# A change to a kernel

A Trainium2 kernel in Tile. Each change is traced through the code before it is run; then its result is given, and at the end why.

## The inputs

From the reference program:

~~~python
D_MODEL = 1024
BATCH = 1
SEQ = 512
DEPTH = 2
HEAD_DIM = 64
DIL_PAIRS = ((128, 1), (512, 4), (2048, 16))
N_DIL_GROUPS = len(DIL_PAIRS)
DIL_HEADS_PER_GROUP = 4
DIL_HEADS = N_DIL_GROUPS * DIL_HEADS_PER_GROUP
SB_HEADS = 4
DIL_WIDTH = DIL_HEADS * HEAD_DIM
SB_WIDTH = SB_HEADS * HEAD_DIM
DIL_OUT_WIDTH = DIL_HEADS_PER_GROUP * HEAD_DIM
N_BRANCHES = 2
IN_COLS = 3 * DIL_WIDTH + 3 * SB_WIDTH + N_BRANCHES * D_MODEL
D_FF = 2816
CONV_WIDTH = 3
ROPE_THETA = 500000.0
ROPE_DIM = HEAD_DIM // 4
Q_BLOCK = 128
NORM_EPS = 1e-5
MAX_POS_OFFSET = 4096
MASK_VALUE = -1e30
kernel_name = "hybrid_dilated_stickbreaking_convffn"
_drawn_inputs = setup_inputs
def setup_inputs(seed: int = 0) -> dict:
    key = jax.random.key(seed)
    ks = jax.random.split(key, 16)
    f32 = jnp.float32
    nrm = lambda k, shape, s: jax.random.normal(k, shape, f32) * s
    x = jax.random.normal(ks[0], (BATCH, SEQ, D_MODEL), f32)
    offset = jax.random.randint(ks[1], (BATCH, 1), 0, MAX_POS_OFFSET, dtype=jnp.int32)
    positions = offset + jnp.arange(SEQ, dtype=jnp.int32)[None, :]
    return {
        "x": x,
        "positions": positions,
        "norm_mix": 1.0 + nrm(ks[2], (DEPTH, D_MODEL), 0.05),
        "w_in": nrm(ks[3], (DEPTH, D_MODEL, IN_COLS), D_MODEL ** -0.5),
        "b_gate": nrm(ks[4], (DEPTH, N_BRANCHES * D_MODEL), 0.1),
        "w_proj_a": nrm(ks[5], (DEPTH, DIL_OUT_WIDTH, D_MODEL), DIL_OUT_WIDTH ** -0.5),
        "w_proj_b": nrm(ks[6], (DEPTH, SB_WIDTH, D_MODEL), SB_WIDTH ** -0.5),
        "w_out": nrm(ks[7], (DEPTH, D_MODEL, D_MODEL), D_MODEL ** -0.5),
        "norm_ffn": 1.0 + nrm(ks[8], (DEPTH, D_MODEL), 0.05),
        "w_up": nrm(ks[9], (DEPTH, D_MODEL, 2 * D_FF), D_MODEL ** -0.5),
        "conv_w": nrm(ks[10], (DEPTH, CONV_WIDTH, D_FF), CONV_WIDTH ** -0.5),
        "conv_b": nrm(ks[11], (DEPTH, D_FF), 0.02),
        "w_down": nrm(ks[12], (DEPTH, D_FF, D_MODEL), D_FF ** -0.5),
        "norm_final": 1.0 + nrm(ks[13], (D_MODEL,), 0.05),
    }
def setup_inputs(seed=0):
    import zlib
    import numpy as np
    out = dict(_drawn_inputs(seed))
    spreads = {}
    factors = {'b_gate': 2.758, 'conv_b': 4.159}
    for name, (base, spread) in spreads.items():
        noise = np.random.default_rng([zlib.crc32(name.encode()), seed]).standard_normal(out[name].shape)
        drawn = base * np.exp(spread * noise) if base else spread * noise
        out[name] = __import__('jax').numpy.asarray(drawn.astype(out[name].dtype))
    for name, factor in factors.items():
        out[name] = (out[name] * factor).astype(out[name].dtype)
    return out
~~~

## The kernel

This version passes the check below.

~~~python
import math
from contextlib import ExitStack, nullcontext
import numpy as np
import concourse.bass as bass
import concourse.tile as tile
from concourse import mybir
from concourse._compat import with_exitstack
F32 = mybir.dt.float32
F32R = mybir.dt.float32r
BF16 = mybir.dt.bfloat16
I32 = mybir.dt.int32
AF = mybir.ActivationFunctionType
ALU = mybir.AluOpType
AX = mybir.AxisListType
PSUM = bass.MemoryType.PSUM
L = 2
T = 512
D = 1024
KD = 8
FF = 2816
MF = 22
EPS = 1e-5
NEG = -1e30
GROUPS = (4, 4, 4, 4, 3, 3)
ND = 4
V_PAIRS = ((11, 6), (7, 8))
NRING = 12
NG = 12
NVT = 8
NB = 32
NRAW = 5
H = (slice(0, 256), slice(256, 512))
LNEXP = "natural_log_exp_and_others"
MIX_ORDER = (("gate", 2), ("gate", 0), ("gate", 1), ("gate", 3), ("p", 0), ("p", 1), ("out", 0), ("p", 2), ("out", 1),
             ("p", 3), ("out", 2), ("out", 3))
CONVS = {0: (0, 1, 2, 3), 1: (4, 5)}
RB_K = 5
SS_M, RB_M = 1, 7
NV = 120
MAGIC = 12582912.0
PI_LO = 3.1415925
C_ID, C_M0, C_M2, C_TRI, C_STR, C_INV, C_SGN = 0, 128, 384, 512, 640, 768, 769
C_N = 770
SHUF = [i + 8 if i % 16 < 8 else i - 8 for i in range(32)]
def ffn_order():
    out, prev, g0 = [], None, 0
    for n in GROUPS:
        for i in range(n):
            out.append(("up", g0, n, g0 + i))
            if prev:
                out += [("dn", *prev, c) for c in range(4 * i // n, 4 * (i + 1) // n)]
        prev, g0 = (g0, n), g0 + n
    return out + [("dn", *prev, c) for c in range(2)]
def weight_plan():
    plan = []
    c256 = lambda c: [(256 * c, 256 * c + 256)]
    v = [("in", range(KD), c256(a) + c256(b)) for a, b in V_PAIRS]
    plan.append(v[0])
    for c in (9, 10):
        plan.append(("in", range(KD), c256(c)))
    plan.append(v[1])
    for c in (0, 3, 1, 4, 2, 5):
        plan.append(("in", range(KD), c256(c)))
    for what, mp in MIX_ORDER:
        if what == "gate":
            plan.append(("in", range(KD), c256(12 + mp)))
            plan.append(("in", range(KD), c256(16 + mp)))
        elif what == "p":
            plan.append(("p", range(4), c256(mp)))
        else:
            plan.append(("out", range(2 * mp, 2 * mp + 2), c256(0) + c256(1)))
    for c in (2, 3):
        plan.append(("out", range(KD), c256(c)))
    for what, g0, n, c in ffn_order():
        if what == "up":
            plan.append(("up", range(KD), [(128 * c, 128 * c + 128), (FF + 128 * c, FF + 128 * c + 128)]))
        elif g0 + n < MF:
            plan.append(("dn", range(g0, g0 + n), c256(c)))
        else:
            plan.append(("dn", range(g0, g0 + n), [(512 * c, 512 * c + 512)]))
    return plan
def plan_cols(p):
    return len(p[1]) * sum(b - a for a, b in p[2])
def shape_constants():
    c = np.zeros((128, C_N), np.float32)
    p = np.arange(128)[:, None]
    f = np.arange(128)[None, :]
    c[:, C_ID:C_ID + 128] = p == f
    c[:, C_M0:C_M0 + 128] = np.where(f >= p, 0.0, NEG)
    c[:, C_M0 + 128:C_M0 + 256] = np.where(f <= p, 0.0, NEG)
    c[:, C_M2:C_M2 + 128] = np.where((f <= p) & (p % 4 == f % 4), 0.0, NEG)
    c[:, C_TRI:C_TRI + 128] = np.where(p >= f, -1.0, 0.0)
    c[:, C_STR:C_STR + 128] = np.where(p < f, 0.0, NEG)
    inv = [float.fromhex(h) for h in ("0x1.0p+0", "0x1.8d275ep-3", "0x1.34119p-5", "0x1.ddee9cp-8",
                                      "0x1.72ba44p-10", "0x1.1f91fp-12", "0x1.be2188p-15", "0x1.5a0f4ep-17")]
    for r in range(128):
        c[r, C_INV] = inv[r % 8]
        c[r, C_SGN] = -1.0 if r % 16 < 8 else 1.0
    return c
@with_exitstack
def trunk(ctx: ExitStack, tc: tile.TileContext, xt_d, pos_d, cst_d, vec_d, w_d, out_d):
    nc = tc.nc
    V, S, G, PE = nc.vector, nc.scalar, nc.gpsimd, nc.tensor
    one = ctx.enter_context(tc.tile_pool(name="one", bufs=1))
    wp = ctx.enter_context(tc.tile_pool(name="wp", bufs=3))
    sp = ctx.enter_context(tc.tile_pool(name="sp", bufs=1))
    tp = ctx.enter_context(tc.tile_pool(name="tp", bufs=2))
    dp = ctx.enter_context(tc.tile_pool(name="dp", bufs=1, space=bass.MemoryType.DRAM))
    pa = ctx.enter_context(tc.tile_pool(name="pa", bufs=4, space=PSUM))
    pt = ctx.enter_context(tc.tile_pool(name="pt", bufs=4, space=PSUM))
    cnt = [0]
    def nm(s):
        cnt[0] += 1
        return f"{s}_{cnt[0]}"
    def slot(name, dt=F32):
        return sp.tile([128, 512], dt, tag="g", name=nm(name), bufs=NG)
    def vslot(name, dt=F32):
        return sp.tile([128, 512], dt, tag="v", name=nm(name), bufs=NVT)
    def vslot_r(name):
        return vslot(name, F32R)
    def bslot(name, dt=F32):
        return sp.tile([128, 512], dt, tag="b", name=nm(name), bufs=NB)
    def bslot_r(name):
        return bslot(name, F32R)
    def scratch(name, dt=F32):
        return temp(name, dt, bufs=4, tag="S")
    def temp(name, dt=F32, bufs=None, shape=(128, 512), tag=None):
        return tp.tile(list(shape), dt, tag=tag or name, name=nm(name), bufs=bufs)
    def acc():
        return pa.tile([128, 512], F32, tag="acc", name=nm("acc"))
    def att(name):
        return pt.tile([128, 512], F32, tag="att", name=nm(name))
    cst = one.tile([128, C_N], F32, name="cst")
    vec = one.tile([128, L * NV + 8], F32, name="vec")
    nc.scalar.dma_start(vec, vec_d)
    pre = S.preload_act_table_set(LNEXP)
    x_dram = dp.tile([128, KD, T], F32, name="x_dram")
    def x_tiles():
        return [sp.tile([128, 2, T], F32, tag="x", name=nm("x"), bufs=4) for _ in range(4)]
    xp = x_tiles()
    x = [xp[k // 2][:, k % 2] for k in range(KD)]
    nc.sync.dma_start(xp[0][:, 0], xt_d[:, 0])
    ident = cst[:, C_ID:C_ID + 128]
    ones = one.tile([128, 128], F32, name="ones")
    V.memset(ones, 1.0)
    eps_t = one.tile([128, 1], F32, name="eps_t")
    V.memset(eps_t, EPS)
    half_pi = one.tile([128, 1], F32, name="half_pi")
    V.memset(half_pi, math.pi / 2)
    Ct = one.tile([128, T], F32, name="Ct")
    St = one.tile([128, T], F32, name="St")
    def rope_tables(after):
        pf = temp("pf", tag="s1")
        V.tensor_copy(pf[0:1], pos[0:1])
        ps = att("pos")
        PE.matmul(ps, ones[0:1], pf[0:1], start=True, stop=True)
        ang = temp("t1", tag="s1")
        V.tensor_scalar(ang, ps, cst[:, C_INV:C_INV + 1], None, op0=ALU.mult)
        kf = temp("t2", tag="ss")
        V.tensor_scalar(kf, ang, 1.0 / (2 * math.pi), MAGIC, op0=ALU.mult, op1=ALU.add)
        V.tensor_scalar(kf, kf, -MAGIC, None, op0=ALU.add)
        c1 = 6.28125
        c2 = float(np.float32(np.round((2 * math.pi - c1) * 2.0 ** 20) / 2.0 ** 20))
        c3 = 2 * math.pi - c1 - c2
        for c in (c1, c2, c3):
            V.scalar_tensor_tensor(ang, kf, -c, ang, op0=ALU.mult, op1=ALU.add)
        V.tensor_scalar(ang, ang, PI_LO, -PI_LO, op0=ALU.min, op1=ALU.max)
        ab = temp("t3", tag="ss")
        with tc.issue_after(after):
            S.activation(ab, ang, AF.Abs)
        S.activation(St, ang, AF.Sin)
        last = S.activation(Ct, ab, AF.Sin, bias=half_pi, scale=-1.0)
        V.tensor_scalar(St, St, cst[:, C_SGN:C_SGN + 1], None, op0=ALU.mult)
        return preload(last)
    def nat(ap):
        return ap.rearrange("p (i r) -> p r i", r=4)
    def per(ap):
        return ap.rearrange("p (r i) -> p r i", r=4)
    def norm_split(k, gcol, st):
        h, lo = bslot_r("xh"), bslot_r("xl")
        g = vec[:, gcol + k:gcol + k + 1]
        S.activation(h, x[k], AF.Copy, scale=g)
        V.scalar_tensor_tensor(lo, x[k], g, h.bitcast(F32), op0=ALU.mult, op1=ALU.subtract)
        st["x", k] = (h, lo)
    def slot_r(name):
        return slot(name, F32R)
    def sq_sum(k, st):
        a = st.setdefault("a", [])
        if k < 2:
            a.append(scratch("sqa"))
            S.activation(a[k], x[k], AF.Square)
        else:
            q = temp("sq", tag="ta")
            S.activation(q, x[k], AF.Square)
            (V if k % 2 else G).tensor_tensor(a[k % 2], a[k % 2], q, ALU.add)
    def preload(after):
        with tc.issue_after(after.ins):
            return S.preload_act_table_set(LNEXP)
    last_nv = [None]
    def r_cols(sums, n, pre):
        ps = att("ss")
        for i, a in enumerate(sums):
            for c in range(n):
                PE.matmul(ps[:, c:c + 1], a[:, 128 * c:128 * c + 128], ones[:, 0:1], start=i + c == 0,
                          stop=i == len(sums) - 1, skip_group_check=True)
        v, y, t = (temp(w, shape=(128, 8))[:, :n] for w in ("nv", "ny", "nt"))
        last_nv[0] = V.tensor_scalar(v, ps[:, :n], 1.0 / D, EPS, op0=ALU.mult, op1=ALU.add)
        with tc.issue_after(pre.ins):
            S.activation(y, v, AF.Ln)
        S.activation(y, y, AF.Exp, scale=-0.5)
        V.scalar_tensor_tensor(t, y, -0.5, v, op0=ALU.mult, op1=ALU.mult)
        V.tensor_tensor(t, t, y, ALU.mult)
        V.scalar_tensor_tensor(y, t, 1.5, y, op0=ALU.add, op1=ALU.mult)
        return y
    last_row, last_num, last_out = [None], [None], [None]
    last_b = []
    def r_rows(y, n):
        rp = att("rb")
        for b in range(n):
            last_row[0] = PE.transpose(rp[:, 128 * b:128 * b + 128], y[:, b:b + 1].to_broadcast([128, 128]), ident)
        return rp
    def rsq(st, pre):
        y = r_cols(st["a"], 4, pre)
        r = one.tile([128, T], F32, tag="rbc", name=nm("rbc"), bufs=1)
        rbc = S.activation(r, r_rows(y, 4), AF.Copy)
        return r, y, rbc
    wpos = [0]
    plan = weight_plan()
    offs = np.cumsum([0] + [plan_cols(p) for p in plan])
    def wraw(what, between=None):
        l, i = divmod(wpos[0], len(plan))
        wpos[0] += 1
        assert plan[i][0] == what
        n, out = plan_cols(plan[i]), []
        for c in range(0, n, 1024):
            e = min(n, c + 1024)
            raw = wp.tile([128, 1024], F32, tag="raw", name=nm("raw"), bufs=NRAW)
            o = int(offs[i]) + c
            if between and c == 0:
                nc.sync.dma_start(raw[:, :512], w_d[l, :, o:o + 512])
                between(0)
                nc.sync.dma_start(raw[:, 512:], w_d[l, :, o + 512:o + 1024])
            else:
                nc.sync.dma_start(raw[:, :e - c], w_d[l, :, o:o + e - c])
            if between:
                between(c // 1024 + 1)
            out += [raw[:, a:min(a + 512, e - c)] for a in range(0, e - c, 512)]
        return out, len(plan[i][1])
    def wsplit(src, n=512):
        hi = wp.tile([128, 512], F32R, tag="w", name=nm("hi"), bufs=NRING)
        lo = wp.tile([128, 512], F32R, tag="w", name=nm("lo"), bufs=NRING)
        S.activation(hi[:, :n], src, AF.Copy)
        V.tensor_tensor(lo[:, :n], src, hi[:, :n].bitcast(F32), ALU.subtract)
        return hi, lo
    def wchunk(what, raw=None):
        raw, nk = raw or wraw(what)
        parts = [wsplit(a, a.shape[1]) for a in raw]
        def get(m, k):
            i = m * nk + k
            return [t[:, i % 4 * 128:i % 4 * 128 + 128] for t in parts[i // 4]]
        return get
    def proj(ps, w, xs, m, k0=0, cols=slice(0, T), after=None):
        n = len(xs)
        ps = ps[:, cols]
        for k in range(n):
            h, lo = xs[k][0][:, cols], xs[k][1][:, cols]
            a, b = w(m, k0 + k)
            with tc.issue_after(after[0]) if after and k >= after[1] else nullcontext():
                PE.matmul(ps, a, h, start=k == 0, stop=False)
                PE.matmul(ps, a, lo, start=False, stop=False)
                last = PE.matmul(ps, b, h, start=False, stop=k == n - 1)
        return last
    def split(src, mk, name):
        h, lo = mk(name + "h"), mk(name + "l")
        S.activation(h, src, AF.Copy)
        V.tensor_tensor(lo, src, h.bitcast(F32), ALU.subtract)
        return h, lo
    def vproj(raw, xs, rt, evict, late=False):
        ps = [acc() for _ in range(4)]
        for k in range(KD):
            hi, lo = wsplit(raw[k])
            ops = [(b, k, x, w, x == 0 and w is hi) for x, w in ((0, hi), (1, hi), (0, lo)) for b in range(4)]
            if k == KD - 1 or late and k < 2:
                ops.sort(key=lambda o: o[0])
            if late and k == 0:
                held, ops = ops[9:], ops[:9]
            elif late and k == 1:
                ops = ops[:9] + held + ops[9:]
            for b, kk, x, w, first in ops:
                PE.matmul(ps[b], xs[kk][x][:, 128 * b:128 * b + 128], w, start=kk == 0 and first,
                          stop=kk == KD - 1 and x == 0 and not first)
        for b in range(4):
            S.activation(evict(b), ps[b], AF.Copy, scale=rt[:, b:b + 1])
    def by_residue(src, b, dst):
        for r in range(4):
            (nc.sync if r % 2 else nc.scalar).dma_start(dst[r][32 * b:32 * b + 32], src[r::4])
    def rope(q, k, perm):
        v = nat if perm else lambda a: a
        p = per if perm else lambda a: a
        parts = [(16 * (4 * a + 2 * i + j), o[i][64 * j:64 * j + 16]) for a, o in enumerate((q, k)) for i in range(2)
                 for j in range(2)]
        o, t = temp("rot", bufs=1), temp("rott", bufs=1)
        for c, src in parts:
            nc.sync.dma_start(o[c:c + 16], src)
        V.stream_shuffle(t, o, SHUF)
        V.tensor_tensor(p(t), p(t), v(St), ALU.mult)
        V.tensor_tensor(p(o), p(o), v(Ct), ALU.mult)
        V.tensor_tensor(o, o, t, ALU.add)
        for c, dst in parts:
            nc.sync.dma_start(dst, o[c:c + 16])
    def b_ops(hk, BT, eng=G):
        def pair(n, k, src, dst, c):
            hi, lo = dst[0][:, c], dst[1][:, c]
            S.activation(hi, src, AF.Copy)
            last_b.append(V.tensor_tensor(lo, src, hi.bitcast(F32), ALU.subtract))
            if n:
                BT[n, k] = hi, lo
        def plain(k):
            t = bslot_r("Bh"), bslot_r("Bl")
            pair(None, k, hs[k], t, slice(0, T))
            for j in range(2):
                BT[f"{1 + k // 4}{j + 1}", k % 4] = [a[:, H[j]] for a in t]
        tu = [temp("T", tag="s1") for _ in range(2)]
        hs = []
        for k in range(KD):
            hs.append(hk(k))
            if k < 4:
                if k % 2 == 0:
                    t = bslot_r("Bh"), bslot_r("Bl")
                pair("11", k, hs[k][:, H[0]], t, H[k % 2])
        q = {(i, j, k): hs[4 * i + k][:, H[j]] for i in range(2) for j in range(2) for k in range(4)}
        yield
        for n, d, a, b in (("1", (0, 0), (0, 1), (0, 0)), ("2", None, (1, 1), (0, 0)), ("3", (0, 1), (1, 1), (0, 1)),
                           ("4", None, (1, 0), None)):
            if n == "4":
                for k in range(4, KD):
                    plain(k)
            for k in range(4):
                if k % 2 == 0:
                    t = bslot_r("Bh"), bslot_r("Bl")
                t2 = tu[k // 2][:, H[k % 2]]
                o = q[(*d, k)] if d else t2
                eng.tensor_tensor(o, q[(*a, k)], q[(*b, k)] if b else t2, ALU.subtract)
                pair(n, k, o, t, H[k % 2])
            if n in ("2", "3"):
                yield
        yield
    def sprod(ps, w, BT, n, start):
        a, b = w
        for k in range(4):
            hi, lo = BT[n, k]
            c = slice(128 * k, 128 * k + 128)
            PE.matmul(ps, a[:, c], hi, start=start and k == 0, stop=False, skip_group_check=True)
            PE.matmul(ps, a[:, c], lo, start=False, stop=False, skip_group_check=True)
            PE.matmul(ps, b[:, c], hi, start=False, stop=k == 3, skip_group_check=True)
    def strassen(raw, BT, out, v=lambda a: a):
        a11, a12, a21, a22 = raw
        X, Y, Z, W = (acc()[:, 0:256] for _ in range(4))
        S1 = temp("ss")
        s1 = temp("s1")
        p1, U2 = s1[:, H[0]], s1[:, H[1]]
        G.tensor_tensor(S1, a21, a22, ALU.add)
        sprod(X, wsplit(a11), BT, "11", True)
        S.activation(p1, X, AF.Copy)
        G.tensor_tensor(a21, a11, a21, ALU.subtract)
        V.tensor_tensor(a11, S1, a11, ALU.subtract)
        sprod(Y, wsplit(a11), BT, "2", True)
        V.tensor_tensor(U2, Y, p1, ALU.add)
        sprod(Z, wsplit(S1), BT, "1", True)
        V.tensor_tensor(p1, Z, U2, ALU.add)
        sprod(W, wsplit(a21), BT, "3", True)
        V.tensor_tensor(out(1, 1), v(W), v(p1), ALU.add)
        sprod(X, wsplit(a12), BT, "21", False)
        last_out[0] = S.activation(out(0, 0), v(X), AF.Copy)
        G.tensor_tensor(a11, a12, a11, ALU.subtract)
        sprod(Z, wsplit(a11), BT, "22", False)
        V.tensor_tensor(out(0, 1), v(Z), v(U2), ALU.add)
        sprod(W, wsplit(a22), BT, "4", False)
        V.tensor_tensor(out(1, 0), v(W), v(U2), ALU.add)
    def bc(ap, n):
        return ap[:, None, :].to_broadcast([128, n, ap.shape[1]])
    def dil_unit(q, k, vv, us, kbs, mask, mst, dst, num):
        nu, nb = len(us), len(kbs) // len(us)
        W, n = nb * 128, 2 * nu
        u0 = us[0]
        nps = att("num").rearrange("p (n t) -> p n t", n=4)
        pTs = []
        pss = [att("qk") for _ in range(2)]
        for i in range(n):
            u, k0 = us[i // 2], kbs[i // 2 * nb] * 128
            for j in range(2):
                rows = slice(64 * j, 64 * j + 64)
                PE.matmul(pss[j][:, i * W:(i + 1) * W], q[i % 2][rows, u * 128:(u + 1) * 128], k[i % 2][rows, k0:k0 + W],
                          start=True, stop=True)
        for j in range(2):
            sc = scratch("sc")
            scv = sc[:, :n * W].rearrange("p (n w) -> p n w", n=n)
            V.scalar_tensor_tensor(scv, pss[j][:, :n * W].rearrange("p (n w) -> p n w", n=n), -0.125, bc(mask, n),
                                   op0=ALU.mult, op1=ALU.subtract)
            mj = mst[:, u0:u0 + nu, j::2]
            V.tensor_reduce(mj, scv.rearrange("p (a i) w -> p a i w", i=2), AX.X, ALU.min)
            ptp = att("pt").rearrange("p (n t) -> p n t", n=4)
            for i in range(n):
                h = 2 * (i % 2) + j
                S.activation(scv[:, i], scv[:, i], AF.Exp, bias=mst[:, us[i // 2], h:h + 1], scale=-1.0,
                             accum_out=dst[:, us[i // 2], h:h + 1])
                for b in range(nb):
                    PE.transpose(ptp[:, i * nb + b], scv[:, i, b * 128:(b + 1) * 128], ident)
            pT = temp("pT", shape=(128, 514), bufs=3, tag="au")[:, 0:512].rearrange("p (n t) -> p n t", n=4)
            S.activation(pT[:, :n * nb], ptp[:, :n * nb], AF.Copy)
            pTs.append(pT)
        for i in range(n):
            for b in range(nb):
                for j in range(2):
                    h = 2 * (i % 2) + j
                    PE.matmul(nps[64 * j:64 * j + 64, i], vv[kbs[i // 2 * nb + b]][:, h * 64:(h + 1) * 64],
                              pTs[j][:, i * nb + b], start=b == 0, stop=b == nb - 1, skip_group_check=True)
        for pr in range(2):
            last_num[0] = S.activation(num[pr][:, u0 * 128:(u0 + nu) * 128].rearrange("p (a t) -> p a t", a=nu),
                                       nps[:, pr:n:2], AF.Copy)
    def sb_pair(q, k, vv, pr):
        pv = att("pv")
        R = [None, None]
        Rs = [None, None]
        for i in (3, 2, 1, 0):
            n = T - 128 * i
            zs = []
            for j in range(2):
                r0 = 64 * j
                z = att("z")[:, :n]
                PE.matmul(z, k[pr][r0:r0 + 64, i * 128:(i + 1) * 128], q[pr][r0:r0 + 64, i * 128:], start=True,
                          stop=False, skip_group_check=True)
                zs.append(z)
            for j in range(2):
                PE.matmul(zs[j][:, :128], id_b, str_b, start=False, stop=False, skip_group_check=True)
            As = []
            for j in range(2):
                z = zs[j]
                e = temp("e", tag="ta")[:, :n]
                S.activation(e, z, AF.Abs)
                S.activation(e, e, AF.Exp, scale=-1.0)
                S.activation(e, e, AF.Ln, bias=1.0)
                s = scratch("sp")[:, :n]
                V.scalar_tensor_tensor(s, z, 0.0, e, op0=ALU.max, op1=ALU.add)
                sh, sl = slot_r("sh")[:, :n], slot_r("sl")[:, :n]
                S.activation(sh, s, AF.Copy)
                V.tensor_tensor(sl, s, sh.bitcast(F32), ALU.subtract)
                PE.matmul(z, tri, sh, start=False, stop=False, skip_group_check=True)
                PE.matmul(z, tri, sl, start=False, stop=i == 3, skip_group_check=True)
                if i < 3:
                    rh, rl = R[j]
                    PE.matmul(z[:, 128:], neg1, rh, start=False, stop=False, skip_group_check=True)
                    PE.matmul(z[:, 128:], neg1, rl, start=False, stop=True, skip_group_check=True)
                a = temp("A", tag="tb")[:, :n]
                S.activation(a, z, AF.Exp)
                As.append(a)
                if i == 3:
                    R[j] = (sh, sl)
                elif i:
                    G.tensor_tensor(s[:, 128:], s[:, 128:], Rs[j], ALU.add)
                    rh = temp("rh", F32R, shape=(128, 514), bufs=3, tag="au")[:, :n]
                    rl = slot_r("rl")[:, :n]
                    S.activation(rh, s, AF.Copy)
                    V.tensor_tensor(rl, s, rh.bitcast(F32), ALU.subtract)
                    R[j] = (rh, rl)
                Rs[j] = s
            for j in range(2):
                h = 2 * pr + j
                PE.matmul(pv[64 * j:64 * j + 64, i * 128:], vv[i][:, h * 64:(h + 1) * 64], As[j],
                          start=i == 3, stop=i == 0, skip_group_check=True)
        return split(pv, slot_r, "yb")
    vcol = lambda l: l * NV
    st = {}
    def load_x(i):
        if i == 0:
            nc.sync.dma_start(xp[0][:, 1], xt_d[:, 1])
        elif i < 4:
            nc.sync.dma_start(xp[i], xt_d[:, 2 * i:2 * i + 2])
    first = wraw("in", load_x)
    nc.sync.dma_start(cst, cst_d)
    pos = temp("pos", I32, tag="ss")
    nc.sync.dma_start(pos[0:1], pos_d)
    for k in range(KD):
        norm_split(k, vcol(0), st)
        sq_sum(k, st)
    tri = one.tile([128, 128], F32R, name="tri")
    V.tensor_copy(tri, cst[:, C_TRI:C_TRI + 128])
    neg1 = one.tile([128, 128], F32R, name="neg1")
    V.tensor_scalar(neg1, ones, -1.0, None, op0=ALU.mult)
    id_b = one.tile([128, 128], BF16, name="id_b")
    V.tensor_copy(id_b, ident)
    str_b = one.tile([128, 128], BF16, name="str_b")
    V.tensor_copy(str_b, cst[:, C_STR:C_STR + 128])
    def final_out(j, rp, tiles):
        for i in tiles:
            o = slot("o").rearrange("p (k t) -> p k t", k=2)
            V.tensor_tensor(o, xp[i][:, :, H[j]], rp[:, None, :].to_broadcast([128, 2, 256]), ALU.mult)
            (nc.sync if i % 2 else nc.scalar).dma_start(out_d[:, 2 * i:2 * i + 2, H[j]], o)
    for l in range(L):
        b0 = vcol(l)
        c_ffn, c_bg, c_cw, c_cb = b0 + 8, b0 + 16, b0 + 32, b0 + 98
        xs = [st["x", k] for k in range(KD)]
        r, rt, rbc = rsq(st, pre)
        va, vb = ([vslot("v") for _ in range(4)] for _ in range(2))
        vproj((first or wraw("in"))[0], xs, rt, lambda b: va[b])
        first = None
        def sb_qk(sc, late):
            w = wchunk("in")
            o = []
            for m in range(2):
                ps = acc()
                proj(ps, w, xs, m)
                t = slot("sbq")
                V.scalar_tensor_tensor(t, ps, sc, r, op0=ALU.mult, op1=ALU.mult)
                o.append(t)
            return o
        q = sb_qk(0.125, False)
        kk = sb_qk(1.0, True)
        stg = {}
        def stage(b):
            stg[b] = scratch("stg")
            return stg[b]
        vproj(wraw("in")[0], xs, rt, stage, True)
        for b in range(4):
            by_residue(stg[b], b, vb)
        vv = [t[:, 0:256] for t in va]
        if l == 0:
            rope_tables(rbc.ins)
        yb = [sb_pair(q, kk, vv, pr) for pr in range(2)]
        def hx(k):
            V.scalar_tensor_tensor(x[k], x[k], vec[:, b0 + k:b0 + k + 1], r, op0=ALU.mult, op1=ALU.mult)
            return x[k]
        BT = {}
        for _ in b_ops(hx, BT):
            pass
        gqk = {}
        gv = [[t[:, 256:512] for t in va]] + [[t[:, 256 * g:256 * g + 256] for t in vb] for g in range(2)]
        def group_qk(g, i):
            perm = g > 0
            if g < 2:
                o = sp.tile([128, 2, T], F32, tag="x", name=nm("qk"), bufs=4)
                o = [o[:, i] for i in range(2)]
            else:
                o = [bslot("qk") for _ in range(2)]
            if perm:
                strassen(wraw("in")[0], BT, lambda i, j: per(o[i])[:, :, 64 * j:64 * j + 64], nat)
            else:
                strassen(wraw("in")[0], BT, lambda i, j: o[i][:, H[j]])
            gqk[g, i] = o
            if i:
                rope(gqk[g, 0], o, perm)
        m0 = temp("m0", shape=(128, 4, 2, 4))
        ml = temp("ml", shape=(128, 3, 2, 16))
        mst, dst = ([m0[:, :, j]] + [ml[:, g, j].rearrange("p (a b) -> p a b", a=4) for g in (1, 2)] for j in range(2))
        num = [[slot("num") for _ in range(2)] for _ in range(3)]
        tri_m = cst[:, C_M0 + 128:C_M0 + 256]
        def units(g, us):
            a = (gqk[g, 0], gqk[g, 1], gv[g])
            o = (mst[g], dst[g], num[g])
            if g:
                dil_unit(*a, us, us, cst[:, C_M2:C_M2 + 128] if g == 2 else tri_m, *o)
            else:
                for u in us:
                    dil_unit(*a, (u,), (u - 1, u) if u else (0,), cst[:, C_M0:C_M0 + 256] if u else tri_m, *o)
        def first_stats():
            ps = att("tr0")
            for b in range(4):
                PE.transpose(ps[0:8, b * 128:(b + 1) * 128], m0[:, b].rearrange("p a b -> p (a b)"), ident)
            rows = scratch("rows")
            V.tensor_copy(per(rows[0:8]), nat(ps[0:8]))
            ps = att("tr1")
            for u in range(4):
                PE.transpose(ps[:, u * 8:(u + 1) * 8], rows[0:8, u * 128:(u + 1) * 128], ident[0:8, 0:8])
            for j in range(2):
                V.tensor_copy(ml[:, 0, j].rearrange("p (b h) -> p b h", b=4), ps[:, :32].rearrange("p (b j h) -> p b j h", b=4, j=2)[:, :, j])
        group_qk(0, 0)
        group_qk(0, 1)
        for g in range(3):
            units(g, (0, 1))
            if g < 2:
                group_qk(g + 1, 0)
            units(g, (2, 3))
            if g < 2:
                group_qk(g + 1, 1)
            if not g:
                first_stats()
        mn = temp("mx", shape=(128, 16))
        V.tensor_tensor(mn, ml[:, 0, 0], ml[:, 1, 0], ALU.min)
        V.tensor_tensor(mn, mn, ml[:, 2, 0], ALU.min)
        ex, wd = (temp(n, shape=(128, 3, 16)) for n in ("ex", "wd"))
        V.tensor_tensor(ex, mn[:, None, :].to_broadcast([128, 3, 16]), ml[:, :, 0], ALU.subtract)
        last_exp = S.activation(ex, ex, AF.Exp)
        V.tensor_tensor(wd, ex, ml[:, :, 1], ALU.mult)
        sm = temp("sm", shape=(128, 16))
        V.tensor_tensor(sm, wd[:, 0], wd[:, 1], ALU.add)
        V.tensor_tensor(sm, sm, wd[:, 2], ALU.add)
        V.reciprocal(sm, sm)
        V.tensor_tensor(ex, ex, sm[:, None, :].to_broadcast([128, 3, 16]), ALU.mult)
        ya = []
        for pr in range(2):
            a = slot("ya")
            for g in (1, 2, 0):
                ps = att("ub")
                e = scratch("uu")
                u4 = ex[:, g].rearrange("p (u h) -> p u h", h=4)[:, :, 2 * pr:2 * pr + 2]
                V.tensor_copy(e.rearrange("p (u h c) -> p u h c", u=4, h=2),
                              u4[:, :, :, None].to_broadcast([128, 4, 2, 64]))
                for u in range(4):
                    PE.transpose(ps[:, u * 128:(u + 1) * 128], e[:, u * 128:(u + 1) * 128], ident)
                n = num[g][pr]
                if g == 1:
                    V.tensor_tensor(a, ps, n, ALU.mult)
                else:
                    t = temp("t0", tag="ta")
                    if g == 2:
                        V.tensor_tensor(t, ps, n, ALU.mult)
                        V.tensor_tensor(a, a, t, ALU.add)
                    else:
                        V.tensor_tensor(per(t), per(ps), nat(n), ALU.mult)
                        b_ = temp("t1", tag="tb")
                        V.tensor_tensor(nat(b_), per(a), per(t), ALU.add)
            ya.append(split(b_, slot_r, "ya"))
        gts, mixed = {}, {}
        def gates(mp):
            if mp < 2:
                o = [sp.tile([128, 2, T], F32, tag="x", name=nm("gp"), bufs=4) for _ in range(2)]
                gt = [o[i // 2][:, i % 2] for i in range(4)]
            else:
                gt = [vslot("gp") if mp == 3 else sp.tile([128, 512], F32, tag="g0", name=nm("gp"), bufs=4) for _ in range(4)]
            for br in range(2):
                strassen(wraw("in")[0], BT, lambda i, j: gt[2 * br + i][:, H[j]])
            gts[mp] = gt
        def merge(mp):
            w, gt = wchunk("p"), gts[mp]
            for br, y in ((1, yb), (0, ya)):
                for j in range(2):
                    t = gt[2 * br + j]
                    c = c_bg + 8 * br + 2 * mp + j
                    with tc.issue_after(last_exp.ins), tc.issue_after((last_out if mp else last_num)[0].ins):
                        last = S.activation(t, t, AF.Sigmoid, bias=vec[:, c:c + 1])
                    ps = att("yp")
                    proj(ps, w, y, j, k0=2 * br)
                    V.tensor_tensor(t, ps, t, ALU.mult)
            for j in range(2):
                V.tensor_tensor(gt[j], gt[j], gt[2 + j], ALU.add)
                mixed[2 * mp + j] = split(gt[j], bslot_r, "mx")
            return last
        first4 = []
        def out_k(i):
            if not i:
                first4.extend(acc() for _ in range(4))
            raw = wraw("out")[0]
            for k in (2 * i, 2 * i + 1):
                a, b = wsplit(raw[k - 2 * i])
                h, lo = mixed[k]
                for m in range(4):
                    c = slice(128 * m, 128 * m + 128)
                    PE.matmul(first4[m], a[:, c], h, start=k == 0, stop=False)
                    PE.matmul(first4[m], a[:, c], lo, start=False, stop=False)
                    PE.matmul(first4[m], b[:, c], h, start=False, stop=k == KD - 1)
        for what, mp in MIX_ORDER:
            if what == "gate":
                gates(mp)
            elif what == "p":
                last_act = merge(mp)
            else:
                out_k(mp)
            if (what, mp) == ("p", 1):
                xp = x_tiles()
                for i in range(4):
                    nc.sync.dma_start(xp[i], (x_dram if l else xt_d)[:, 2 * i:2 * i + 2])
                    x[2 * i:2 * i + 2] = [xp[i][:, 0], xp[i][:, 1]]
        mixed = [mixed[k] for k in range(KD)]
        st = {}
        pre = preload(last_act)
        for m in range(KD):
            if m < 4:
                ps = first4[m]
            else:
                if m % 2 == 0:
                    w = wchunk("out")
                ps = acc()
                proj(ps, w, mixed, m % 2)
            V.tensor_tensor(x[m], ps, x[m], ALU.add)
            norm_split(m, c_ffn, st)
            sq_sum(m, st)
        xs = [st["x", k] for k in range(KD)]
        r, rt, rbc = rsq(st, pre)
        BT = {}
        def hk(k):
            h = (vslot if k < NVT else slot)("h")
            V.scalar_tensor_tensor(h, x[k], vec[:, c_ffn + k:c_ffn + k + 1], r, op0=ALU.mult, op1=ALU.mult)
            return h
        stage = b_ops(hk, BT, V)
        ups = {}
        def up(m):
            if m < ND:
                au = sp.tile([128, 512], F32, tag="g0", name=nm("au"), bufs=4)
                gt = scratch("gt")
                w = wchunk("up")
                for j, (o, ps) in enumerate(((au, acc()), (gt, acc()))):
                    proj(ps, w, xs, j, after=(last_row[0].ins, 0 if m else RB_K) if m + j and m < 2 else None)
                    V.tensor_tensor(o, ps, r, ALU.mult)
            else:
                gt = temp("gt", tag="tb")
                au = temp("au", shape=(128, 514), bufs=3)
                strassen(wraw("up")[0], BT, lambda i, j: (gt if i else au)[:, H[j]])
            ups[m] = au, gt
        def conv(m):
            au, gt = ups[m]
            cw = [vec[:, c_cw + 22 * j + m:c_cw + 22 * j + m + 1] for j in range(3)]
            cv = temp("cv", tag="ta")
            S.activation(cv, au[:, 0:512], AF.Identity, scale=cw[2], bias=vec[:, c_cb + m:c_cb + m + 1])
            with tc.issue_after(last_b[-1].ins) if m < ND else nullcontext():
                V.scalar_tensor_tensor(cv[:, 1:512], au[:, 0:511], cw[1], cv[:, 1:512], op0=ALU.mult, op1=ALU.add)
            V.scalar_tensor_tensor(cv[:, 2:512], au[:, 0:510], cw[0], cv[:, 2:512], op0=ALU.mult, op1=ALU.add)
            last = S.activation(cv, cv, AF.Silu)
            V.tensor_tensor(gt, gt, cv, ALU.mult)
            gs[m] = split(gt, vslot_r if m % 4 == 3 else slot_r, "g")
            return last
        st, gs = {}, {}
        for what, g0, n, c in ffn_order():
            if what == "up":
                if c < ND:
                    next(stage)
                up(c)
                if c == ND - 1:
                    for _ in stage:
                        pass
                elif c >= ND:
                    for m in CONVS.get(c - ND, (c,)):
                        last_act = conv(m)
                continue
            ys = [gs[m] for m in range(g0, g0 + n)]
            if g0 + n < MF:
                w = wchunk("dn")
                for j in range(2):
                    m = 2 * c + j
                    ps = att("dn")
                    proj(ps, w, ys, j)
                    V.tensor_tensor(x[m], ps, x[m], ALU.add)
                continue
            if c == 0:
                pre = preload(last_act)
                ws = []
            ws.append(wchunk("dn"))
            if l + 1 < L:
                for m in range(4 * c, 4 * c + 4):
                    ps = att("dn")
                    proj(ps, ws[c], ys, m % 4)
                    V.tensor_tensor(x[m], ps, x[m], ALU.add)
                    if m % 2:
                        nc.scalar.dma_start(x_dram[:, m - 1:m + 1], xp[m // 2])
                    norm_split(m, vcol(l + 1), st)
                    sq_sum(m, st)
            elif c == 1:
                g = L * NV
                for j in range(2):
                    sums = []
                    for m in range(KD):
                        ps, xm = att("dn"), x[m][:, H[j]]
                        last = proj(ps, ws[m // 4], ys, m % 4, cols=H[j])
                        V.tensor_tensor(xm, ps[:, H[j]], xm, ALU.add)
                        q = (scratch("sqa") if m == 0 else temp("sq", tag="ta"))[:, 0:256]
                        S.activation(q, xm, AF.Square)
                        S.activation(xm, xm, AF.Copy, scale=vec[:, g + m:g + m + 1])
                        if m in (0, KD - 1):
                            sums.append(q)
                        else:
                            (G if m in (2, 4) else V).tensor_tensor(sums[0], sums[0], q, ALU.add)
                        if j and m in (SS_M, RB_M):
                            with tc.issue_after(last.ins):
                                if m == SS_M:
                                    y = r_cols(prev, 2, pre)
                                else:
                                    rp = r_rows(y, 2)[:, 0:256]
                                    final_out(0, rp, range(2))
                    prev = sums
                y = r_cols(sums, 2, pre)
                with tc.issue_after(last_nv[0].ins):
                    final_out(0, rp, (2, 3))
                final_out(1, r_rows(y, 2)[:, 0:256], range(4))
def kernel(x, positions, norm_mix, w_in, b_gate, w_proj_a, w_proj_b, w_out, norm_ffn, w_up, conv_w, conv_b, w_down,
           norm_final):
    import concourse.bacc as _bacc
    import concourse.tile as _tile
    from concourse import mybir as _mybir
    from concourse.bass_utils import run_bass_kernel_spmd as _run
    A = np.asarray
    con = np.ascontiguousarray
    cols = lambda a: A(a).reshape(-1, 128).T
    vec = np.concatenate(
        [b for l in range(L) for b in (cols(A(norm_mix)[l]), cols(A(norm_ffn)[l]), cols(A(b_gate)[l]),
                                       cols(A(conv_w)[l]), cols(A(conv_b)[l]))] + [cols(norm_final)], axis=1)
    mats = {"in": A(w_in), "p": np.concatenate([A(w_proj_a), A(w_proj_b)], axis=1), "out": A(w_out), "up": A(w_up),
            "dn": A(w_down)}
    def chunk(name, ks, rng):
        w = mats[name].reshape(L, -1, 128, mats[name].shape[2])[:, ks.start:ks.stop]
        w = np.concatenate([w[..., a:b] for a, b in rng], axis=3)
        if len(rng) == 2 and name in ("in", "out"):
            return w.transpose(0, 2, 1, 3).reshape(L, 128, -1)
        w = w.reshape(L, len(ks), 128, -1, 128)
        return w.transpose(0, 2, 3, 1, 4).reshape(L, 128, -1)
    arrays = {
        "xt": con(A(x).reshape(T, KD, 128).transpose(2, 1, 0)),
        "pos": con(A(positions).reshape(1, T)),
        "cst": shape_constants(),
        "vec": con(vec),
        "w": con(np.concatenate([chunk(*p) for p in weight_plan()], axis=2)),
    }
    nc = _bacc.Bacc("TRN2", target_bir_lowering=False, num_devices=1, dynamic_dma_scratch_size=512)
    args = [nc.dram_tensor(f"in_{n}_dram", a.shape, _mybir.dt.from_np(a.dtype), kind="ExternalInput").ap()
            for n, a in arrays.items()]
    out = nc.dram_tensor("out_0_dram", (128, KD, T), F32, kind="ExternalOutput").ap()
    with _tile.TileContext(nc, schedule_with_timeline_sim=True) as tc:
        trunk(tc, *args, out)
    r = _run(nc, [{f"in_{n}_dram": a for n, a in arrays.items()}], core_ids=[0])
    return con(r.results[0]["out_0_dram"].transpose(2, 1, 0)).reshape(1, T, D)
~~~

## The check

Each version is built for the chip and then run in the instruction-level simulator with its race detector on. The run must end, and the outputs must be finite and agree with the reference within bounds. A version can fail by a data race, a semaphore race, a deadlock, NaN or inf, wrong values, a read of memory that it has not written, or a refusal by the build. The simulator fills memory that was never written with NaN and refuses most reads of bytes that still belong to an earlier tile. Tile gives a tile its slot at its first write; tiles of one tag take their slots in the order in which the code first writes them, while other ready work may be reordered; a deadlock over slots is found when the kernel is built.

## Change 1, to the kernel above

~~~diff
--- before.py
+++ after.py
@@ -420,9 +420,47 @@
                                        nps[:, pr:n:2], AF.Copy)
     def sb_pair(q, k, vv, pr):
         pv = att("pv")
-        R = [None, None]
-        Rs = [None, None]
-        for i in (3, 2, 1, 0):
+        two = lambda a: a.rearrange("p (j n) -> p j n", j=2)
+        mm = lambda o, a, b, stop=False: PE.matmul(o, a, b, start=False, stop=stop, skip_group_check=True)
+        for i in (3, 2):
+            n = T - 128 * i
+            z = att("z")[:, :2 * n]
+            PE.matmul(two(z)[:, :, :128], id_b, str_b[:, None, :].to_broadcast([128, 2, 128]), start=True, stop=False,
+                      skip_group_check=True)
+            for j in range(2):
+                r0 = 64 * j
+                mm(two(z)[:, j], k[pr][r0:r0 + 64, i * 128:(i + 1) * 128], q[pr][r0:r0 + 64, i * 128:])
+            e = temp("e", tag="ta")[:, :2 * n]
+            S.activation(e, z, AF.Abs)
+            S.activation(e, e, AF.Exp, scale=-1.0)
+            S.activation(e, e, AF.Ln, bias=1.0)
+            s = scratch("sp")[:, :2 * n]
+            V.scalar_tensor_tensor(s, z, 0.0, e, op0=ALU.max, op1=ALU.add)
+            sh, sl = slot_r("sh")[:, :2 * n], slot_r("sl")[:, :2 * n]
+            S.activation(sh, s, AF.Copy)
+            V.tensor_tensor(sl, s, sh.bitcast(F32), ALU.subtract)
+            mm(z, tri, sh)
+            mm(z, tri, sl, i == 3)
+            if i == 3:
+                R, Rs = (sh, sl), s
+            else:
+                mm(two(z)[:, :, 128:], neg1, two(R[0]))
+                mm(two(z)[:, :, 128:], neg1, two(R[1]), True)
+            a = temp("A", tag="tb")[:, :2 * n]
+            S.activation(a, z, AF.Exp)
+            if i == 2:
+                G.tensor_tensor(two(s)[:, :, 128:], two(s)[:, :, 128:], two(Rs), ALU.add)
+                rh = temp("rh", F32R, shape=(128, 514), bufs=3, tag="au")[:, :2 * n]
+                rl = slot_r("rl")[:, :2 * n]
+                S.activation(rh, s, AF.Copy)
+                V.tensor_tensor(rl, s, rh.bitcast(F32), ALU.subtract)
+                R = [(rh[:, n * j:n * j + n], rl[:, n * j:n * j + n]) for j in range(2)]
+                Rs = [s[:, n * j:n * j + n] for j in range(2)]
+            for j in range(2):
+                h = 2 * pr + j
+                PE.matmul(pv[64 * j:64 * j + 64, i * 128:], vv[i][:, h * 64:(h + 1) * 64], a[:, n * j:n * j + n],
+                          start=i == 3, stop=False, skip_group_check=True)
+        for i in (1, 0):
             n = T - 128 * i
             zs = []
             for j in range(2):
@@ -446,17 +484,14 @@
                 S.activation(sh, s, AF.Copy)
                 V.tensor_tensor(sl, s, sh.bitcast(F32), ALU.subtract)
                 PE.matmul(z, tri, sh, start=False, stop=False, skip_group_check=True)
-                PE.matmul(z, tri, sl, start=False, stop=i == 3, skip_group_check=True)
-                if i < 3:
-                    rh, rl = R[j]
-                    PE.matmul(z[:, 128:], neg1, rh, start=False, stop=False, skip_group_check=True)
-                    PE.matmul(z[:, 128:], neg1, rl, start=False, stop=True, skip_group_check=True)
+                PE.matmul(z, tri, sl, start=False, stop=False, skip_group_check=True)
+                rh, rl = R[j]
+                PE.matmul(z[:, 128:], neg1, rh, start=False, stop=False, skip_group_check=True)
+                PE.matmul(z[:, 128:], neg1, rl, start=False, stop=True, skip_group_check=True)
                 a = temp("A", tag="tb")[:, :n]
                 S.activation(a, z, AF.Exp)
                 As.append(a)
-                if i == 3:
-                    R[j] = (sh, sl)
-                elif i:
+                if i:
                     G.tensor_tensor(s[:, 128:], s[:, 128:], Rs[j], ALU.add)
                     rh = temp("rh", F32R, shape=(128, 514), bufs=3, tag="au")[:, :n]
                     rl = slot_r("rl")[:, :n]
@@ -467,7 +502,7 @@
             for j in range(2):
                 h = 2 * pr + j
                 PE.matmul(pv[64 * j:64 * j + 64, i * 128:], vv[i][:, h * 64:(h + 1) * 64], As[j],
-                          start=i == 3, stop=i == 0, skip_group_check=True)
+                          start=False, stop=i == 0, skip_group_check=True)
         return split(pv, slot_r, "yb")
     vcol = lambda l: l * NV
     st = {}
~~~

### Trace

1. The diff, hunk by hunk.
   - Hunk 1 drops the `R` and `Rs` lists and adds lambdas `two` and `mm`. It handles i = 3 and 2 in a new loop with one `z` tile (tag "att") for both heads. The tags "ta", "S", "g", "tb" and "au" now get one tile where two were taken. The old loop keeps i = 1, 0.
   - Hunk 2 makes the `neg1` products unconditional in the old loop, sets `stop=False` on `tri, sl`, and turns `elif i:` into `if i:`.
   - Hunk 3 makes `start=False` for the pv products of i = 1, 0.

2. Shapes. For i = 3, n = 128, so `z` is 256 columns and `two(z)` is [128, 2, 128]. For i = 2, n = 256, so `z` is 512 columns of fp32, 2048 bytes, which is exactly one PSUM bank. No product leaves a bank.

3. Does the mask product open the accumulation correctly? `PE.matmul(two(z)[:, :, :128], id_b, str_b[:, None, :].to_broadcast(...), start=True` clears the bits of the whole bank on all four quadrants. At i = 3 it writes columns 0–255. At i = 2 it writes 0–127 and 256–383. The q·k products then carry `start=False`. At i = 2, j = 0 covers columns 0–255: 0–127 have their bit set and add, while 128–255 have it clear and overwrite. For j = 1, 256–383 add and 384–511 overwrite. Both heads get mask plus scores, and no column keeps old data. The moving operand is bf16 with a zero step in the middle dimension, 256 elements against 256 output columns. The values agree.

4. Who writes `z`, and from which rows of the array? The q·k line is `mm(two(z)[:, j], k[pr][r0:r0 + 64, ...], q[pr][r0:r0 + 64, i * 128:])` with `r0 = 64 * j`. For j = 0 the operands start at partition 0 and take 64 rows, so row groups 0–1. For j = 1 they start at partition 64, so row groups 2–3. Both outputs span partitions 0–127 of the same tile, hence the same bank and all four quadrants. At i = 3 the columns are 0–127 and 128–255; at i = 2, 0–255 and 256–511.

5. Can these two run at the same time? They are successive in the code. Both wait only for the mask product and for q and kk, which are ready by then. The Trainium skill's TensorE page says matmuls on distinct row groups run concurrently in the array, with starts about 4 ns apart. An issue order on the queue therefore does not keep the second from writing while the first streams its 128 or 256 columns.

6. Does disjointness of the columns help? The Trainium skill's PSUM page says different row tiles cannot access one PSUM bank at the same time, and that software must order them. It reports that two TensorE writes from different row tiles of one tiling mode into one bank × quadrant raise the collision error at four or more columns. Here there are 128 columns or more, so disjoint columns close nothing.

7. Does the framework insert an order? For two TensorE instructions in one tile it leaves queue order only. That suffices except across row tiles of one tiling mode; giving each row tile its own PSUM tile avoids the conflict. The removed code did that: `z = att("z")[:, :n]` was taken inside `for j in range(2)`, so heads 0 and 1 had different banks. `dil_unit` likewise uses `pss[j]` by row half. The kept i = 1, 0 loop still has separate `zs`. In the new loop no line between the j = 0 and j = 1 products waits on anything, so the suspicion stands: an unordered pair of writes to one bank, at i = 3 of the first pair in layer 0.

8. The products after it. `mm(z, tri, sh)` takes all 128 rows and depends, through ScalarE and VectorE, on both q·k products having finished. `neg1` with `two(R[0])`: at i = 2 the output is [128, 2, 128] and `sh` of i = 3 is 256 columns seen as [128, 2, 128], so the shapes match. The last one stops the group.

9. Running sums. At i = 2, `sh` and `sl` are taken from `s` before `G.tensor_tensor(two(s)[:, :, 128:], ..., two(Rs), ALU.add)`. `rh` and `rl` then hold the sum over 2·256 columns. At i = 1, `R[j]` is 256 columns and `z[:, 128:]` is 384 − 128 = 256. At i = 0 the widths are 384 and 384. GpSimd touches SBUF only.

10. Slots. "S": one tile each for i = 3 and i = 2, then two for i = 1; the i = 3 tile is free after the addition, so four suffice. "au": one `rh` at i = 2 and two at i = 1 give three live against `bufs=3`. "att": `pv` plus at most two z tiles at once against four. "g": fewer `sh`, `sl` and `rl` tiles than before. No wait on a slot closes into a cycle.

11. pv. At i = 3, `start=True` for j = 0 covers partitions 0–63 and for j = 1 partitions 64–127, so the cleared quadrants are disjoint. These take K = 128 on different column tiles, which may share a bank. i = 2, 1, 0 carry `start=False`; columns new at each i find clear bits and overwrite. Hunk 3 matches, since i is never 3 there.

12. Weighing. The arithmetic, shapes, bits and slots hold. What remains is the pair of step 4: two row tiles writing one bank with only queue order between them, at i = 3 and i = 2 of every `sb_pair`. The forecast is that the race check reports a PSUM bank conflict between the j = 0 and j = 1 score products, first at i = 3. No competing fault was found before it.

Verdict before the run: it fails with a data race (chance of passing: 7 in 100).

### Result

The version failed with a data race.

~~~text
PsumBankConflict: PSUM bank conflict (core 0): PE WRITE(z_130_672) and the earlier PE WRITE(z_130_672) both use PSUM bank 6, partitions 0-31, and nothing orders them: the earlier instruction is PE instruction #304 and engine PE is only synchronized with PE instructions through #228. PSUM collision: two Tensor Engine matmuls from different row tiles (stationary operands at SBUF partitions 0 and 64, tiling mode 64x128) write the same PSUM bank quadrant (partitions 0-127 and 0-127) without ordering. The PE array runs different row tiles of one tiling mode concurrently; on trn2 this is NRT error 1004 (PSUM_COLLISION) at 4 or more fp32 columns per matmul and silently wrong sums at 1-2 columns.
Prior Instruction I-674 :  PE Matmult out=[dt.float32@z_130_672_set:[[512, 128], [1, 128]]] in=[dt.float32@sbq_79_385_set+384:[[512, 64], [1, 128]], dt.float32@sbq_93_459_set+384:[[512, 64], [1, 128]]] start_tensor_calc=False stop_tensor_calc=False tile_size=(64, 128) tile_position=(0, 0) 
Current Instruction I-675 :  PE Matmult out=[dt.float32@z_130_672_set+128:[[512, 128], [1, 128]]] in=[dt.float32@sbq_79_385_set+33152:[[512, 64], [1, 128]], dt.float32@sbq_93_459_set+33152:[[512, 64], [1, 128]]] start_tensor_calc=False stop_tensor_calc=False tile_size=(64, 128) tile_position=(64, 0)  update:S[PE_49]+=3
~~~

## Trying a fix

Step 4 of the trace found it, and steps 5 to 7 hold. The message's `z_130_672` products, I-674 at tile position (0, 0) and I-675 at (64, 0), are the i = 3 scores of j = 0 and 1. A repair must put another engine's wait between them.

~~~diff
--- before.py
+++ after.py
@@ -428,9 +428,9 @@
             PE.matmul(two(z)[:, :, :128], id_b, str_b[:, None, :].to_broadcast([128, 2, 128]), start=True, stop=False,
                       skip_group_check=True)
+            e = temp("e", tag="ta")[:, :2 * n]
             for j in range(2):
                 r0 = 64 * j
                 mm(two(z)[:, j], k[pr][r0:r0 + 64, i * 128:(i + 1) * 128], q[pr][r0:r0 + 64, i * 128:])
-            e = temp("e", tag="ta")[:, :2 * n]
-            S.activation(e, z, AF.Abs)
+                S.activation(two(e)[:, j], two(z)[:, j], AF.Abs)
             S.activation(e, e, AF.Exp, scale=-1.0)
             S.activation(e, e, AF.Ln, bias=1.0)
~~~

Head 0's `Abs` waits for its score product, and head 1's product waits for that read, since Tile serializes two engines on one bank even at disjoint columns. The row tiles are then ordered through ScalarE. Each `Abs` reads columns already complete with mask and score, so the values stay. No tile is added. The risks are that bank tracking misses the disjoint columns, or that a hidden fault in the merged products shows; both look small. Chance of passing: 86 in 100.

The patched version passed the check.

The pass confirms that a ScalarE read between the two score products orders them, and that the merged loop's values hold in the simulator; the patched version was not run on a chip. It cures the fault at i = 3 and i = 2. It gives up the single `Abs` over both heads and the overlap of the two products. "A repair must put another engine's wait between them" is too strong: a separate PSUM tile for each head would also do.

## Why change 1 failed

The deciding rule is on the Trainium skill's PSUM page: TensorE writes from different row tiles of one tiling mode into one bank and quadrant need an order from software, whichever columns they use. Before the change, `z = att("z")[:, :n]` stood inside `for j in range(2)`, so each head had its own bank.

On a chip, the same page gives PSUM_COLLISION, error 1004, for such writes at four or more fp32 columns, and here there are 128 or more. No chip run is shown.

The trace in hindsight. The forecast reached the real cause, and steps 4 to 7 decided it. The message settles the doubt of step 7 for i = 3. It does not name the layer or the pair of heads, but its tile numbers give both. Counting the calls of `nm`, `sbq_79` is `q[0]`, `sbq_93` is `kk[0]` and `z_130` is the first `z`, all of layer 0. The failing version was built before it was run, so no deadlock over slots was found, in line with step 10. Its run stopped at the i = 3 score products, before the arithmetic of steps 3, 8, 9 and 11 could be judged. The patched version keeps all of that except the single `Abs`, and its pass bears that arithmetic out.

To carry over. When a change merges two heads' PSUM tiles into one, check the start partitions of the stationary operands: matmuls from different row tiles of one tiling mode must not write the same bank and quadrant without an order between them, even where their output columns are disjoint.
